# A change to a kernel

A Trainium2 kernel in Tile. Each change is traced through the code before it is run; then its result is given, and at the end why.

## The inputs

From the reference program:

~~~python
D_MODEL = 1024
BATCH = 1
SEQ = 512
DEPTH = 2
N_EVEN = (DEPTH + 1) // 2
N_ODD = DEPTH // 2
A_CHUNK = 128
A_GROUPS = 4
A_WIDTH = D_MODEL // 2
A_GROUP_DIM = A_WIDTH // A_GROUPS
B_HEADS = 8
B_NOPE = 64
B_ROPE = 32
B_VDIM = 64
B_Q_RANK = 384
B_KV_RANK = 256
B_BLOCK = 128
B_WIDTH = B_HEADS * B_VDIM
ROPE_THETA = 10000.0
EVEN_IN = 2 * A_WIDTH + B_Q_RANK + B_KV_RANK + B_ROPE
C_HEADS = 4
C_DK = D_MODEL // 2 // C_HEADS
C_DV = D_MODEL // C_HEADS
C_GATE_RANK = 16
C_GATE_TAU = 16.0
C_CHUNK = 64
ODD_IN = 2 * C_HEADS * C_DK + 2 * C_HEADS * C_DV + C_GATE_RANK
D_FF = 4 * D_MODEL
ALPHA = (2.0 * DEPTH) ** 0.25
BETA = (8.0 * DEPTH) ** -0.25
LN_EPS = 1e-5
kernel_name = "hybrid_gmlp_mla_gla_deepnorm"
_drawn_inputs = setup_inputs
def setup_inputs(seed: int = 0) -> dict:
    key = jax.random.key(seed)
    ks = jax.random.split(key, 26)
    def nrm(k, shape, scale):
        return jax.random.normal(k, shape, jnp.float32) * scale
    def gain(k, shape):
        return 1.0 + nrm(k, shape, 0.02)
    d = D_MODEL
    return {
        "x": nrm(ks[0], (BATCH, SEQ, d), 1.0),
        "positions": jnp.broadcast_to(jnp.arange(SEQ, dtype=jnp.int32), (BATCH, SEQ)),
        "ln1_g": gain(ks[1], (DEPTH, d)),
        "ln1_b": nrm(ks[2], (DEPTH, d), 0.02),
        "ln2_g": gain(ks[3], (DEPTH, d)),
        "ln2_b": nrm(ks[4], (DEPTH, d), 0.02),
        "w_in_even": nrm(ks[5], (N_EVEN, d, EVEN_IN), d ** -0.5),
        "a_w_s": nrm(ks[6], (N_EVEN, A_GROUPS, A_CHUNK, A_CHUNK), A_CHUNK ** -0.5),
        "a_b_s": 1.0 + nrm(ks[7], (N_EVEN, A_GROUPS, A_CHUNK), 0.1),
        "a_ln_g": gain(ks[8], (N_EVEN, A_GROUPS, A_GROUP_DIM)),
        "a_ln_b": nrm(ks[9], (N_EVEN, A_GROUPS, A_GROUP_DIM), 0.02),
        "b_q_norm": gain(ks[10], (N_EVEN, B_Q_RANK)),
        "b_kv_norm": gain(ks[11], (N_EVEN, B_KV_RANK)),
        "b_w_uq": nrm(ks[12], (N_EVEN, B_Q_RANK, B_HEADS * (B_NOPE + B_ROPE)), B_Q_RANK ** -0.5),
        "b_w_ukv": nrm(ks[13], (N_EVEN, B_KV_RANK, B_HEADS * (B_NOPE + B_VDIM)), B_KV_RANK ** -0.5),
        "w_out_even": nrm(ks[14], (N_EVEN, A_WIDTH + B_WIDTH, d), BETA * (A_WIDTH + B_WIDTH) ** -0.5),
        "w_in_odd": nrm(ks[15], (N_ODD, d, ODD_IN), d ** -0.5),
        "c_w_gate": nrm(ks[16], (N_ODD, C_GATE_RANK, C_HEADS * C_DK), C_GATE_RANK ** -0.5),
        "c_b_gate": nrm(ks[17], (N_ODD, C_HEADS * C_DK), 0.1),
        "c_ln_g": gain(ks[18], (N_ODD, C_DV)),
        "c_ln_b": nrm(ks[19], (N_ODD, C_DV), 0.02),
        "w_out_odd": nrm(ks[20], (N_ODD, C_HEADS * C_DV, d), BETA * (C_HEADS * C_DV) ** -0.5),
        "w_ff1": nrm(ks[21], (DEPTH, d, D_FF), d ** -0.5),
        "w_ff2": nrm(ks[22], (DEPTH, D_FF, d), BETA * D_FF ** -0.5),
    }
def setup_inputs(seed=0):
    import zlib
    import numpy as np
    out = dict(_drawn_inputs(seed))
    spreads = {}
    factors = {'a_b_s': 3.214,
     'a_ln_g': 34.892,
     'a_ln_b': 31.459,
     'b_q_norm': 8.0,
     'b_kv_norm': 8.0,
     'c_b_gate': 6.236,
     'c_ln_g': 26.301,
     'c_ln_b': 25.96}
    for name, (base, spread) in spreads.items():
        noise = np.random.default_rng([zlib.crc32(name.encode()), seed]).standard_normal(out[name].shape)
        drawn = base * np.exp(spread * noise) if base else spread * noise
        out[name] = __import__('jax').numpy.asarray(drawn.astype(out[name].dtype))
    for name, factor in factors.items():
        out[name] = (out[name] * factor).astype(out[name].dtype)
    return out
~~~

## The kernel

This version passes the check below. Parts that the changes do not touch are left out, as marked.

~~~python
import itertools
import math
from collections import deque
from contextlib import ExitStack
import numpy as np
import concourse.bass as bass
import concourse.tile as tile
from concourse import mybir
from concourse._compat import with_exitstack
F32 = mybir.dt.float32
F32R = mybir.dt.float32r
I32 = mybir.dt.int32
# ... lines 13 to 15 left out
P = 128
D = 1024
S = 512
NT = S // P
KD = D // P
DFF = 4 * D
# ... lines 22 to 38 left out
WG = 1024
def two_pi_parts():
    rest, parts = 2.0 * math.pi, []
    for _ in range(3):
# ... lines 43 to 45 left out
        parts.append(c)
        rest -= c
    return parts + [float(np.float32(rest))]
class Fill:
# ... lines 50 to 53 left out
    def add(self, gen, w):
        self.q.append(gen)
        self.left += w
        return gen
    def _step(self):
        try:
            c = next(self.q[0])
# ... lines 61 to 79 left out
def trunk(ctx: ExitStack, tc: tile.TileContext, a: dict, out: bass.AP):
    nc = tc.nc
    ctx.enter_context(tc.manual_schedule(engines={mybir.EngineType.PE}))
    const = ctx.enter_context(tc.tile_pool(name="const", bufs=1))
    wp = ctx.enter_context(tc.tile_pool(name="wp", bufs=8))
    sm = ctx.enter_context(tc.tile_pool(name="sm", bufs=6))
    ps = ctx.enter_context(tc.tile_pool(name="ps", bufs=1, space=bass.MemoryType.PSUM))
    XH = const.tile([P, KD, S], F32R, name="XH")
    XL = const.tile([P, KD, S], F32R, name="XL")
# ... lines 89 to 95 left out
    cycle = itertools.cycle(["mm", "sc", "mm", "sc", "mm", "o"])
    def bank(name, tag=None):
        tag = tag or next(cycle)
        return ps.tile([P, 512], F32, tag=tag, name=name, bufs=BANKS[tag])
    def granule(src, kb, cols, pool=wp, raw=None):
        n = kb * cols
        if raw is None:
            raw = wp.tile([P, WG], F32, tag="raw", name="raw", bufs=3)
        hi = pool.tile([P, WG], F32R, tag="whi", name="whi")
        lo = pool.tile([P, WG], F32R, tag="wlo", name="wlo")
        nc.sync.dma_start(raw[:, :n].rearrange("p (k c) -> p k c", k=kb), src.rearrange("(k p) c -> p k c", p=P))
        nc.scalar.copy(hi[:, :n], raw[:, :n])
        nc.vector.tensor_tensor(lo[:, :n], raw[:, :n], hi[:, :n].bitcast(F32), ALU.subtract)
        v = lambda x: x[:, :n].rearrange("p (k c) -> p k c", k=kb)
        return v(hi), v(lo)
    def weave(a, b, n):
        live = True
        while live:
            live = False
            for g, m in ((b, 1), (a, n)):
                for _ in range(m):
                    c = next(g, None)
                    if c is None:
                        break
                    live = True
                    yield c
    def granules(w, r0, rows, kb, cols, pool=wp):
        return [granule(w[r:r + kb * P, cols], kb, cols.stop - cols.start, pool) for r in range(r0, r0 + rows, kb * P)]
    def mm3(acc, lh, ll, rh, rl, first, last):
        nc.tensor.matmul(acc, lh, rh, start=first, stop=False)
        nc.tensor.matmul(acc, lh, rl, start=False, stop=False)
        nc.tensor.matmul(acc, ll, rh, start=False, stop=last)
    def split(hi, lo, src):
        nc.scalar.copy(hi, src)
        nc.vector.tensor_tensor(lo, src, hi.bitcast(F32), ALU.subtract)
    def rsqrt_(var, n, eps=LN_EPS):
# ... lines 132 to 135 left out
        nc.vector.tensor_scalar(v, var, eps, None, ALU.add)
        nc.vector.tensor_scalar(w, var, eps, -0.5, ALU.add, ALU.mult)
        nc.vector.tensor_scalar(y.bitcast(I32), v.bitcast(I32), -0.5, MAGIC_RSQRT, ALU.mult, ALU.add)
        for _ in range(3):
# ... lines 140 to 144 left out
            nc.vector.scalar_tensor_tensor(y, t, 1.5, y, ALU.add, ALU.mult)
        return y
    def tb(t):
        return slice(t * P, (t + 1) * P)
    def to_xT(src, k0, nk, t):
        for k in range(0, nk, 4):
            m = min(4, nk - k)
            pt = bank("xt", "tp")
            for j in range(m):
                nc.tensor.transpose(pt[:, j * P:(j + 1) * P], src[:, (k + j) * P:(k + j + 1) * P], ident)
            split(XH[:, k0 + k:k0 + k + m, tb(t)], XL[:, k0 + k:k0 + k + m, tb(t)],
                  pt[:, :m * P].rearrange("p (k c) -> p k c", k=m))
# ... lines 157 to 159 left out
    def new_stats():
        return [sm.tile([P, 2, 6], F32, tag="st", name="st", bufs=8) for _ in range(NT)]
    def add_cols(t, cols, acc, first, stats=()):
        x = XN[:, t, cols]
        nc.vector.scalar_tensor_tensor(x, x, ALPHA if first else 1.0, acc, ALU.mult, ALU.add)
        n = (cols.stop - cols.start) // max(1, len(stats))
        for i, st in enumerate(stats):
            nc.vector.bn_stats(st, x[:, i * n:(i + 1) * n])
    def add_half(t, n, acc, first, stats):
        add_cols(t, slice(n * 512, (n + 1) * 512), acc, first, [stats[t][:, n]] if stats else ())
    def ln_block(t, stats):
# ... lines 171 to 173 left out
        nc.vector.scalar_tensor_tensor(x, x, mv[:, 0:1], LG, ALU.subtract, ALU.mult)
        rs = rsqrt_(mv[:, 1:2], 1)
        nc.vector.scalar_tensor_tensor(x, x, rs, LB, ALU.mult, ALU.add)
    def ln_store(t, stats):
# ... lines 178 to 183 left out
        nc.vector.tensor_scalar(w, mv[:, 1:2], LN_EPS, -0.5, ALU.add, ALU.mult)
        for c in (slice(0, 512), slice(512, D)):
            nc.vector.scalar_tensor_tensor(x[:, c], x[:, c], mv[:, 0:1], LG[:, c], ALU.subtract, ALU.mult)
        nc.vector.reciprocal(y, q)
        nc.vector.tensor_scalar(z, y, y, w, ALU.mult, ALU.mult)
        nc.vector.scalar_tensor_tensor(rs, z, 1.5, y, ALU.add, ALU.mult)
        for c in (slice(0, 512), slice(512, D)):
            nc.vector.scalar_tensor_tensor(x[:, c], x[:, c], rs, LB[:, c], ALU.mult, ALU.add)
            nc.sync.dma_start(out[tb(t), c], x[:, c])
    def norms(mm, stats, bt=None):
        for t in range(NT):
            mm(t, 0, 0, KD)
            yield
# ... lines 197 to 200 left out
            ln_block(t, stats[t])
            yield
    def block_T(t):
        to_xT(XN[:, t, :], 0, KD, t)
    def act_stat(acc, lh, ll, g, per, ks, last):
        for k in ks:
            wh, wl = g[k // per]
            mm3(acc, lh[k], ll[k], wh[:, k % per], wl[:, k % per], k == 0, k == last)
    def in_order():
        return tc.manual_schedule(engines={mybir.EngineType.DVE})
    def xblk(t):
        return [XH[:, k, tb(t)] for k in range(KD)], [XL[:, k, tb(t)] for k in range(KD)]
    HALF_S, HK_, GF = S // 2, KD // 2, 2 * P
    PRODUCTS = {"P1": ("A11", "B11"), "P2": ("A12", "B21"), "p3": ("s4", "B22"), "p4": ("A22", "t4"),
                "p5": ("s1", "t1"), "p6": ("s2", "t2"), "p7": ("s3", "t3")}
    ff_T = {}
    def ff(layer, hp, fp, xp, out_proj, prefetch):
        w1, w2 = a["w_ff1"][layer], a["w_ff2"][layer]
        NG = DFF // 2 // GF
        lo_t, hi_t = slice(0, HALF_S), slice(HALF_S, S)
# ... lines 221 to 259 stand in the diff
        raws, got_w = {}, {}
# ... lines 261 to 268 stand in the diff
                raws[g, m] = raw
                nc.sync.dma_start(raw.rearrange("p (k c) -> p k c", k=HK_), w1v(*BLOCK[m], g))
        def sum1(g, n):
            if n in SUM and (g, n) not in raws:
# ... lines 273 to 288 stand in the diff
        def load2(c, n, half):
            r = half * 2048 + c * GF
            raw = wp.tile([P, WG], F32, tag="raw", name="raw", bufs=3)
            nc.sync.dma_start(raw.rearrange("p (k c) -> p k c", k=2),
                              w2[r:r + GF, n * 512:(n + 1) * 512].rearrange("(k p) c -> p k c", p=P))
# ... lines 294 to 300 stand in the diff
        hq = {}
        def relu2(g, i, j, src, into=None):
            hh = hp.tile([P, 2, HALF_S], F32R, tag="hh", name="hh")
            hl = hp.tile([P, 2, HALF_S], F32R, tag="hl", name="hl")
            r = into if into is not None else fp.tile([P, S], F32, tag="q", name="r")
            f = lambda z: z.rearrange("p j t -> p (j t)")
            nc.scalar.activation(r, src, AF.Relu)
            nc.scalar.activation(f(hh), r, AF.Square)
            nc.vector.tensor_tensor(r, r, r, ALU.mult)
            nc.vector.tensor_tensor(f(hl), r, f(hh).bitcast(F32), ALU.subtract)
# ... lines 311 to 330 stand in the diff
            X = LB[:, g % 2 * 512:(g % 2 + 1) * 512]
            bk = lambda z: banks[g, z]
            hq.setdefault(g, {})
            def step(name, needs, fn):
                if name not in done and needs <= done:
                    done.add(name)
                    fn()
            def c22():
                r = fp.tile([P, S], F32, tag="q", name="c22")
                nc.vector.tensor_tensor(r, X, bk("d"), ALU.subtract)
                relu2(g, 1, 1, r, r)
            def c12():
                nc.vector.tensor_tensor(bk("c"), X, bk("c"), ALU.subtract)
                relu2(g, 0, 1, bk("c"))
            def c21():
                nc.vector.tensor_tensor(bk("d"), bk("d"), V, ALU.subtract)
                relu2(g, 1, 0, bk("d"))
            step("p1s", {"P1"}, lambda: nc.scalar.copy(V, bk("a")))
            step("V", {"p1s", "p6"}, lambda: nc.vector.tensor_tensor(V, bk("b"), V, ALU.subtract))
            step("X", {"V", "p5"}, lambda: nc.vector.tensor_tensor(X, V, bk("e"), ALU.subtract))
            step("C11", {"P2"}, lambda: relu2(g, 0, 0, bk("a")))
# ... lines 352 to 378 stand in the diff
        def upto(n, loads=None):
            while at["load"] < min(len(wseq), n + (LOADS if loads is None else loads)):
                w = wseq[at["load"]]
                at["load"] += 1
                (load2(*w[1:]) if w[0] == "w2" else load1(*w))
            while at["terms"] < min(len(wseq), n):
                w = wseq[at["terms"]]
                i = at["terms"]
# ... lines 387 to 411 stand in the diff
                st = sm.tile([P, 4, 6], F32, tag="st", name="st", bufs=8)
# ... lines 413 to 424 stand in the diff
            stats, accs = new_stats(), {}
# ... lines 426 to 432 stand in the diff
                pass
        (close_final if layer == DEPTH - 1 else close_blocks)()
        return got
    def even_mixer(mp):
        w_in = a["w_in_even"][0]
        KT = XN[:B_QK].rearrange("p t (h s) -> p (t h) s", s=S)
        V = mp.tile([P, NT, B_HEADS, B_VDIM], F32, name="V")
        UT = mp.tile([P, 4, S], F32, name="UT")
        GQ = mp.tile([P, 640], F32, name="GQ")
        AG, AB, CM = LG[:, :A_WIDTH], LG[:, A_WIDTH:], LB[:, 512:]
        BS = GQ[:, :512].rearrange("p (g t) -> p g t", g=A_GROUPS)
        WST = mp.tile([P, A_GROUPS, P], F32, name="WST")
        POSI = mp.tile([P, NT], I32, name="POSI")
        POS = mp.tile([P, NT], F32, name="POS")
        INV = mp.tile([P, HALF], F32, name="INV")
        ANG = mp.tile([P, NT, HALF], F32, name="ANG")
        KR_ = mp.tile([P, NT, HALF], F32, name="KRD")
        SIN = mp.tile([P, NT, HALF], F32, name="SIN")
        COS = mp.tile([P, NT, HALF], F32, name="COS")
# ... lines 452 to 457 left out
        gkv = [granule(w_in[r:r + 2 * P, c0 + 384:c0 + 672], 2, 288, raw=UT[:, 0:2].rearrange("p f s -> p (f s)") if r == 6 * P else None)
# ... lines 459 to 465 left out
        def angles():
# ... lines 467 to 469 left out
            nc.vector.tensor_scalar(KR_, ANG, 1.0 / (2.0 * math.pi), MAGIC_ROUND, ALU.mult, ALU.add)
            nc.vector.tensor_scalar(KR_, KR_, -MAGIC_ROUND, None, ALU.add)
            for c in two_pi_parts():
                nc.vector.scalar_tensor_tensor(ANG, KR_, -c, ANG, ALU.mult, ALU.add)
# ... lines 474 to 476 left out
            nc.vector.tensor_scalar(ANG, ANG, -1.0, math.pi / 2.0, ALU.mult, ALU.add)
            nc.scalar.activation(COS, ANG, AF.Sin)
        def rope(dst, src, t, h):
            x = src.rearrange("p h (two d) -> p h two d", two=2)
# ... lines 481 to 487 left out
            nc.vector.tensor_tensor(o[:, :, 0], m1[:, :h, 0], m2[:, :h, 1], ALU.subtract)
            nc.vector.tensor_tensor(o[:, :, 1], m1[:, :h, 1], m2[:, :h, 0], ALU.add)
        chs = [mp.tile([P, 5, P], F32R, tag="ch", name="ch", bufs=NT) for _ in range(NT)]
        cls = [mp.tile([P, 5, P], F32R, tag="cl", name="cl", bufs=NT) for _ in range(NT)]
        cns, krs = {}, []
        def latent(t, g, k0, nk, n):
            acc = bank("c", "mm")
# ... lines 495 to 500 left out
            nc.vector.scalar_tensor_tensor(cn[:, :r], acc[:, :r], rs, GQ[:, k0 * P:k0 * P + r], ALU.mult, ALU.mult)
            if k0:
                kr = mp.tile([P, 1, B_ROPE], F32, tag="kr", name="kr", bufs=NT)
                rope(kr, acc[:, r:n].unsqueeze(1), t, 1)
                krs.append(kr)
            cns[t, k0] = cn
        def latent_T(t, k0, nk):
            pt = bank("ct", "tp")
            cn = cns.pop((t, k0))
            for j in range(nk):
                nc.tensor.transpose(pt[:, j * P:(j + 1) * P], cn[:, j * P:(j + 1) * P], ident)
            split(chs[t][:, k0:k0 + nk], cls[t][:, k0:k0 + nk], pt[:, :nk * P].rearrange("p (k c) -> p k c", k=nk))
# ... lines 513 to 516 left out
        def gelu2(dst, x):
            g = mp.tile([P, S], F32, tag="gl", name="gl", bufs=2)
            nc.scalar.activation(g, x, AF.Square, scale=math.sqrt(0.044715))
            nc.vector.scalar_tensor_tensor(g, g, 1.0, x, ALU.add, ALU.mult)
            nc.scalar.activation(g, g, AF.Tanh, scale=math.sqrt(2.0 / math.pi))
            nc.vector.scalar_tensor_tensor(dst, g, 1.0, x, ALU.add, ALU.mult)
        def u_gen(f, g):
            acc = bank("u", "mm")
            jc = slice(f % 2 * P, (f % 2 + 1) * P)
            for k in range(KD):
                wh, wl = g[k // 4]
                mm3(acc, wh[:, k % 4, jc], wl[:, k % 4, jc], XH[:, k], XL[:, k], k == 0, k == KD - 1)
                if k == KD - 1:
                    gelu2(UT[:, f], acc)
                yield 0.64
        vgs, ybs = {}, {}
        def v_gen(t, g):
            acc = bank("v", "mm")
            xh, xl = xblk(t)
            for k in range(KD):
                act_stat(acc, xh, xl, g, 2, [k], KD - 1)
                if k == KD - 1:
                    v_norm(t, acc)
                yield 0.64
        def v_norm(t, acc):
# ... lines 542 to 549 left out
            for i in range(A_GROUPS):
                ag = AG[:, i * P:(i + 1) * P]
                ab = AB[:, i * P:(i + 1) * P]
                nc.vector.scalar_tensor_tensor(vg[:, i], vg[:, i], mv[:, i, 0:1], ag, ALU.subtract, ALU.mult)
                nc.vector.scalar_tensor_tensor(vg[:, i], vg[:, i], rs[:, i:i + 1], ab, ALU.mult, ALU.add)
            vgs[t] = vg
        def mix(t):
            acc = bank("mix", "mm")
# ... lines 558 to 560 left out
            nc.vector.tensor_tensor(ya, acc.rearrange("p (g t) -> p g t", g=A_GROUPS), BS, ALU.add)
            nc.vector.scalar_tensor_tensor(ya, UT[:, :, tb(t)], 0.5, ya, ALU.mult, ALU.mult)
            split(XH[:, 0:4, tb(t)], XL[:, 0:4, tb(t)], ya)
        def y_T(t):
            to_xT(ybs[t], 4, 4, t)
        def mix_gen(t):
            mix(t)
            yield 0.9
        def yT_gen(t):
            y_T(t)
            yield 0.45
        qns, kns, qts = {}, {}, {}
        def kv_gen(t):
            kn = kns[t] = mp.tile([P, B_HEADS, B_QK], F32, tag="kn", name="kn", bufs=1)
            nc.gpsimd.tensor_copy(kn[:, :, B_NOPE:], krs[t].broadcast_to([P, B_HEADS, B_ROPE]))
            for n in range(2):
                acc = bank("kv", "mm")
                wh, wl = ukv[n]
                for k in range(2):
                    mm3(acc, chs[t][:, 3 + k], cls[t][:, 3 + k], wh[:, k], wl[:, k], k == 0, k == 1)
                av = acc.rearrange("p (h d) -> p h d", h=4)
                nc.scalar.copy(kn[:, 4 * n:4 * n + 4, :B_NOPE], av[:, :, :B_NOPE])
                nc.vector.tensor_copy(V[:, t, 4 * n:4 * n + 4, :], av[:, :, B_NOPE:])
                yield 1.28
        def q_gen(t):
            qn = qns[t] = mp.tile([P, B_HEADS, B_QK], F32, tag="qn", name="qn", bufs=1)
            for n in range(2):
                acc = bank("q", "mm")
                for k in range(3):
                    wh, wl = uq[n][k // 2]
                    mm3(acc[:, :384], chs[t][:, k], cls[t][:, k], wh[:, k % 2], wl[:, k % 2], k == 0, k == 2)
                av = acc[:, :384].rearrange("p (h d) -> p h d", h=4)
                nc.scalar.copy(qn[:, 4 * n:4 * n + 4, :B_NOPE], av[:, :, :B_NOPE])
                rope(qn[:, 4 * n:4 * n + 4, B_NOPE:], av[:, :, B_NOPE:], t, 4)
                yield 1.44
        def head_T(dst, src):
            for n in range(2):
                pt = bank("qkt", "tp")
                for j in range(4):
                    nc.tensor.transpose(pt[:B_QK, j * P:(j + 1) * P], src[:, 4 * n + j, :], ident)
                nc.scalar.copy(dst[:, 4 * n:4 * n + 4, :], pt[:B_QK].rearrange("p (k c) -> p k c", k=4))
                yield 0.43
        def kT_gen(t):
            yield from head_T(KT[:, :, tb(t)], kns[t])
        def qT_gen(t):
            qt = qts[t] = mp.tile([P, B_HEADS, P], F32, tag="qt", name="qt", bufs=3)
            yield from head_T(qt[:B_QK], qns[t])
        prs, pTs, os, dens = {}, {}, {}, {}
        def scores(t, h):
# ... lines 610 to 612 left out
            sc = bank("sc", "sc")
            nc.tensor.matmul(sc[:, :N], qts[t][:B_QK, h, :], KT[:, h, :N], start=True, stop=True)
            pr = prs[t, h] = mp.tile([P, S], F32, tag="pr", name="pr", bufs=3)
            mx = sm.tile([P, 1], F32, tag="mx", name="mx")
            nc.vector.tensor_tensor_reduce(pr[:, :N], sc[:, :N], CM[:, S - N:], scale=B_QK ** -0.5, scalar=-3.0e38,
                                           op0=ALU.add, op1=ALU.max, accum_out=mx)
            nc.vector.tensor_scalar(mx, mx, -1.0, None, ALU.mult)
            nc.scalar.activation(pr[:, :N], pr[:, :N], AF.Exp, bias=mx, accum_out=dens[t][:, h:h + 1])
        def probs_T(t, h):
            N = (t + 1) * P
            pr = prs.pop((t, h))
            pt = bank("pt", "tp")
            for j in range(t + 1):
                nc.tensor.transpose(pt[:, j * P:(j + 1) * P], pr[:, j * P:(j + 1) * P], ident)
            pT = pTs[t, h] = mp.tile([P, S], F32, tag="pT", name="pT", bufs=2)
            nc.scalar.copy(pT[:, :N], pt[:, :N])
        def weighted(t, h):
            if h == 0:
                os[t] = bank("o", "o").rearrange("p (h d) -> p h d", h=B_HEADS)
            pT = pTs.pop((t, h))
# ... lines 633 to 641 left out
        def heads_of(t):
            return itertools.chain(kT_gen(t), qT_gen(t))
        idle = mp.tile([P, P], F32, tag="cn", name="idle", bufs=3)
        nc.vector.memset(idle, 0.0)
        def warm(n):
            acc = bank("warm", "o")
# ... lines 648 to 662 left out
        gq = granules(w_in, 0, D, 2, slice(c0, c0 + 384))
# ... lines 664 to 670 left out
        gu = {0: granules(w_in, 0, D, 4, slice(0, 256))}
        ukv = [granule(a["b_w_ukv"][0][:, n * 512:(n + 1) * 512], 2, 512) for n in range(2)]
        uq = [[granule(a["b_w_uq"][0][k0 * P:(k0 + nk) * P, n * 384:(n + 1) * 384], nk, 384)
               for k0, nk in ((0, 2), (2, 1))] for n in range(2)]
# ... lines 675 to 751 left out
    def out_proj_even(left):
        mix, y_T, gs0, accs = left
# ... lines 754 to 762 left out
    def odd_mixer(mp, v0_granules):
# ... lines 764 to 776 left out
        def nat_gen(dst, c0, n, ts, g, gated):
            for t in ts:
                acc = bank("vg", "sc")
                xh, xl = xblk(t)
                d = dst[:, t, n * 512:(n + 1) * 512]
                for k in range(KD):
# ... lines 783 to 789 left out
                    if k == KD - 1:
                        done.add((gated, t, n))
                    yield 0.64
        def nat(dst, c0, n, gated=False, ts=range(NT), g=None):
            g = g or granules(w_in, 0, D, 2, slice(c0 + n * 512, c0 + (n + 1) * 512))
            yield from nat_gen(dst, c0, n, ts, g, gated)
        qks = {}
        def qk_gen(h):
            kq = qks[h] = mp.tile([P, 2 * S + 2 * WIDE[0]], F32, tag="kq", name="kq", bufs=2)
            for dst, c0, scale in ((kq[:, S:2 * S], h * P, C_DK ** -0.5), (kq[:, :S], HK + h * P, 1.0)):
                wh, wl = granule(w_in[:, c0:c0 + P], KD, P)
                acc = bank("qk", "sc")
                for k in range(KD):
                    mm3(acc, wh[:, k], wl[:, k], XH[:, k], XL[:, k], k == 0, k == KD - 1)
                    if k == KD - 1:
                        nc.scalar.mul(dst, acc, scale)
                    yield 0.64
        bs = {}
        def gates(wz):
            es = []
            for h in range(C_HEADS):
                lg = bank("lg", ("mm", "mm", "mm", "o")[h])
                nc.tensor.matmul(lg, wz[:, h * P:(h + 1) * P], wz[:, S:], start=True, stop=True)
                e = mp.tile([P, S], F32, tag="b", name="b", bufs=C_HEADS)
                la = mp.tile([P, S], F32, tag=("at", "qb", "kh", "at")[h], name="la", bufs=3)
                nc.scalar.activation(e, lg, AF.Abs, bias=BG[:, h:h + 1])
                nc.vector.tensor_scalar(la, lg, BG[:, h:h + 1], 0.0, ALU.add, ALU.min)
                nc.scalar.activation(e, e, AF.Exp, scale=-1.0)
                es.append((e, la))
            for h, (e, la) in enumerate(es):
                nc.scalar.activation(e, e, AF.Ln, bias=1.0)
                nc.vector.tensor_tensor(la, la, e, ALU.subtract)
                nc.vector.tensor_tensor_scan(e, RST, la, 0.0, ALU.mult, ALU.add)
# ... lines 823 to 825 left out
        def chunk_steps(h):
            kq, b = qks[h], bs[h]
            k_, q = kq[:, :S], kq[:, S:2 * S]
            at = mp.tile([P, NT, P], F32, tag="at", name="at", bufs=3)
            nc.gpsimd.memset(at, 0.0)
            pd = bank("pd", "tp")
            for c in range(NT):
                nc.tensor.matmul(pd[:, tb(c)], k_[:, tb(c)], q[:, tb(c)], start=True, stop=True)
            def prepare(H):
                nb = S // (2 * H)
                v4 = lambda z: z.rearrange("p (n two k) -> p n two k", two=2, k=H)
                bm = v4(b)[:, :, 0, H - 1:H].broadcast_to([P, nb, H])
                e = mp.tile([P, S], F32, tag="e", name="e", bufs=3)
                nc.vector.tensor_tensor(v4(e)[:, :, 0], bm, v4(b)[:, :, 0], ALU.subtract)
                nc.vector.tensor_tensor(v4(e)[:, :, 1], v4(b)[:, :, 1], bm, ALU.subtract)
                nc.scalar.activation(e, e, AF.Exp, scale=SC)
                x = mp.tile([P, S], F32, tag="xl", name="xl", bufs=2)
                src = kq[:, :2 * (S + H)].rearrange("p (two r) -> p two r", two=2)[:, :, :S]
                src = src.rearrange("p two (n m) -> p n two m", m=2 * H)[:, :, :, :H]
                nc.vector.tensor_tensor(v4(x), v4(e), src, ALU.mult)
                return x
            def multiply(H, x):
# ... lines 848 to 856 left out
                pl = bank("pl", "tp")
# ... lines 858 to 867 left out
            for H in WIDE + NARROW:
                x = prepare(H)
                yield
# ... lines 871 to 873 left out
            qb = mp.tile([P, S], F32, tag="qb", name="qb", bufs=3)
            e = mp.tile([P, S], F32, tag="e", name="e", bufs=3)
# ... lines 876 to 880 left out
            e2 = mp.tile([P, S], F32, tag="e", name="e2", bufs=3)
            nc.vector.tensor_tensor(c4(e2), bl.broadcast_to([P, NT, P]), c4(b), ALU.subtract)
            nc.scalar.activation(e2, e2, AF.Exp, scale=SC)
            nc.vector.tensor_tensor(e2, e2, k_, ALU.mult)
            yield
            multiply(*prev)
            yield
            pt = bank("kh", "tp")
            for c in range(NT - 1):
                nc.tensor.transpose(pt[:, tb(c)], e2[:, tb(c)], ident)
            kh = mp.tile([P, NT, P], F32, tag="kh", name="kh", bufs=3)
            nc.scalar.copy(kh[:, :NT - 1].rearrange("p c d -> p (c d)"), pt[:, :(NT - 1) * P])
            heads[h] = (at, qb, kh, ebl)
        def head_out(h, tag="mm"):
            at, qb, kh, ebl = heads[h]
            hv = slice(h * C_DV, (h + 1) * C_DV)
            st = None
            for c2 in range(0, NT, 2):
                op = bank("o1", tag).rearrange("p (c d) -> p c d", c=2)
                bst = sm.tile([P, 2, 6], F32, tag="bs", name="bs")
                mv = sm.tile([P, 2, 2], F32, tag="mv2", name="mv2")
                for c in (c2, c2 + 1):
                    o = op[:, c - c2]
                    sn = None
                    if c < NT - 1:
                        u = bank("su", "o")[:, :C_DV]
# ... lines 907 to 910 left out
                        else:
                            nc.vector.scalar_tensor_tensor(sn, st, ebl[:, c:c + 1], u, ALU.mult, ALU.add)
# ... lines 913 to 918 left out
                    yield 1.28 if 0 < c < NT - 1 else 0.85
# ... lines 920 to 927 left out
                nc.vector.tensor_tensor(z, z, bc(CB), ALU.add)
                while (True, c2 + 1, h // 2) not in done:
                    yield 0.0
# ... lines 931 to 933 left out
        for _ in range(2 * KD):
            next(v0)
        block_T(NT - 1)
        for _ in range(KD):
            next(v0)
# ... lines 939 to 944 left out
        mraw = wp.tile([P, WG], F32, tag="raw", name="mraw", bufs=3)
# ... lines 946 to 949 left out
        zraw = wp.tile([P, WG], F32, tag="raw", name="zraw", bufs=3)[:, :KD * C_GATE_RANK]
        zraw = zraw.rearrange("p (k c) -> p k c", k=KD)
        zw = wp.tile([P, WG], F32R, tag="whi", name="zw")[:, :3 * KD * R2]
        zw = zw.rearrange("p (k r two c) -> p k r two c", k=KD, r=3, two=2)
        wz = wp.tile([P, WG], F32R, tag="wlo", name="wz")[:3 * R2]
        shp = [P, KD, 3, C_GATE_RANK]
        nc.sync.dma_start(zraw, w_in[:, o_zg:].rearrange("(k p) c -> p k c", p=P))
        nc.scalar.copy(zw[:, :, :, 0], zraw.unsqueeze(2).broadcast_to(shp))
        nc.vector.tensor_tensor(zw[:, :, :, 1], zraw.unsqueeze(2).broadcast_to(shp), zw[:, :, :, 0].bitcast(F32), ALU.subtract)
        nc.scalar.copy(wz[:, :S], WGR)
        nc.vector.tensor_tensor(wz[2 * R2:, :S], WGR[2 * R2:], wz[2 * R2:, :S].bitcast(F32), ALU.subtract)
        acc = bank("zg", "sc")[:3 * R2]
        for k in range(KD):
            for x in (XH, XL):
                nc.tensor.matmul(acc, zw[:, k].rearrange("p r two c -> p (r two c)"), x[:, k],
                                 start=k == 0 and x is XH, stop=k == KD - 1 and x is XL)
        nc.scalar.copy(wz[:, S:], acc)
        nc.vector.tensor_tensor(wz[R2:2 * R2, S:], acc[R2:2 * R2], wz[R2:2 * R2, S:].bitcast(F32), ALU.subtract)
        fill.add(qk_gen(0), 10.2)
# ... lines 969 to 973 left out
        fill.add(v0, 5.1)
        fill.add(qk[1], 10.2)
        fill.add(nat(V, 2 * HK, 1), 20.5)
        fill.add(qk[2], 10.2)
        fill.add(nat(G, 2 * HK + HV, 0, True), 20.5)
        ho0 = fill.add(weave(qk[3], head_out(0), 4), 14.5)
        g1w = weave(g1, head_out(1), 4)
        fill.add(g1w, 24.8)
        fill.run(2.5)
        for h in range(C_HEADS):
# ... lines 984 to 987 left out
            for _ in chunk_steps(h):
                fill.run(SLOT)
        for _ in weave(g1w, head_out(2), 3):
            pass
        return head_out, G
    def out_proj_odd(left):
        head_out, G = left
        w = a["w_out_odd"][0]
        gs = [granules(w, 0, D, 2, slice(n * 512, (n + 1) * 512)) for n in range(2)]
        stats = new_stats()
        accs = {}
        def y_T(t, h0, nh):
            to_xT(G[:, t, h0 * C_DV:(h0 + nh) * C_DV], 2 * h0, 2 * nh, t)
        def part(t, n):
            acc = bank("op", "mm")
            for k in range(4):
                act_stat(acc, *xblk(t), gs[n], 2, [k], KD - 1)
                yield 0.64
            accs[t, n] = acc, 4
        def early():
            y_T(0, 0, 2)
            yield 0.43
            y_T(1, 0, 2)
            yield 0.43
            yield from part(0, 0)
            y_T(2, 0, 2)
            yield 0.43
            y_T(3, 0, 2)
            yield 0.43
            yield from part(1, 0)
            yield from part(0, 1)
        for _ in weave(early(), head_out(3, "sc"), 2):
            pass
        load_ln(a["ln1_g"][1], a["ln1_b"][1])
        steps = out_steps(gs, stats, accs)
        with in_order():
            y_T(0, 2, 2)
            y_T(1, 2, 2)
            next(steps)
            y_T(2, 2, 2)
            y_T(3, 2, 2)
        return steps
    v0_cols = 2 * C_HEADS * C_DK
    load_v0 = lambda: granules(a["w_in_odd"][0], 0, D, 2, slice(v0_cols, v0_cols + 512))
    with tc.tile_pool(name="m0", bufs=1) as mp:
        left = even_mixer(mp)
        with in_order():
            steps = out_proj_even(left)
    with (tc.tile_pool(name="h0", bufs=8) as hp, tc.tile_pool(name="f0", bufs=6) as fp,
          tc.tile_pool(name="x0", bufs=1) as xp, in_order()):
        v0 = ff(0, hp, fp, xp, steps, load_v0)
    with tc.tile_pool(name="m1", bufs=1) as mp:
        steps = out_proj_odd(odd_mixer(mp, v0))
    with (tc.tile_pool(name="h1", bufs=8) as hp, tc.tile_pool(name="f1", bufs=6) as fp,
          tc.tile_pool(name="x1", bufs=1) as xp, in_order()):
        ff(1, hp, fp, xp, steps, None)
def shape_constants():
    i = np.arange(P)
    causal = np.zeros((P, S), np.float32)
    causal[:, S - P:] = np.where(i[None, :] <= i[:, None], 0.0, NEG)
    masks = np.zeros((P, 5, P), np.float32)
    s, t = i[:, None], i[None, :]
    masks[:, 0] = (s // WIDE[-1] < t // WIDE[-1]) | (s == t)
    for n, H in enumerate(NARROW):
        masks[:, n + 1] = (s // (2 * H) == t // (2 * H)) & (s % (2 * H) < H) & (t % (2 * H) >= H)
    reset = np.ones(S, np.float32)
    reset[::P] = 0.0
    inv = (ROPE_THETA ** (-np.arange(HALF, dtype=np.float64) / HALF)).astype(np.float32)
    return {"c_ident": np.eye(P, dtype=np.float32), "c_causal": causal, "c_masks": masks.reshape(P, 5 * P), "c_reset": reset, "c_inv": inv}
_INS = ["x", "positions", "ln1_g", "ln1_b", "ln2_g", "ln2_b", "w_in_even", "a_w_s", "a_b_s", "a_ln_g", "a_ln_b",
        "b_q_norm", "b_kv_norm", "b_w_uq", "b_w_ukv", "w_out_even", "w_in_odd", "c_w_gate", "c_b_gate", "c_ln_g",
        "c_ln_b", "w_out_odd", "w_ff1", "w_ff2"]
def kernel(**inputs):
    import concourse.bacc as bacc
    from concourse.bass_utils import run_bass_kernel_spmd
    nc = bacc.Bacc("TRN2", target_bir_lowering=False, num_devices=1, dynamic_dma_scratch_size=1024)
    arrays, args = {}, {}
# ... lines 1065 to 1069 left out
    out = nc.dram_tensor("out_0", (1, S, D), F32, kind="ExternalOutput").ap()
# ... lines 1071 to 1074 left out
~~~

## The check

Each version is built for the chip and then run in the instruction-level simulator with its race detector on. The run must end, and the outputs must be finite and agree with the reference within bounds. A version can fail by a data race, a semaphore race, a deadlock, NaN or inf, wrong values, a read of memory that it has not written, or a refusal by the build. The simulator fills memory that was never written with NaN and refuses most reads of bytes that still belong to an earlier tile. Tile gives a tile its slot at its first write; tiles of one tag take their slots in the order in which the code first writes them, while other ready work may be reordered; a deadlock over slots is found when the kernel is built. The race detector takes semaphore waits and drains, with what follows from them, as order. Queue order serves between TensorE's matmuls and transposes, except in the row-tile case below; on another engine it does not order a compute instruction's write after an earlier compute instruction's read, whatever the distance. It also counts as data races, when nothing orders them, two engines on one PSUM bank and 32-partition quadrant, reads included; two matmuls from different row tiles of one tiling mode into one bank and quadrant; and two Pool instructions in which different Q7 cores both read or both write the same 16 partitions, the cores being counted from each operand's start partition. A wait on an engine's compute instruction covers its earlier compute instructions. Most reads of SBUF or PSUM bytes last written under another tensor's name are refused, padding included.

## Change 1, to the kernel above

~~~diff
--- before.py
+++ after.py
@@ -221,39 +221,44 @@
         lo_k, hi_k = slice(0, HK_), slice(HK_, KD)
         ops = {"A11": (XH[:, lo_k, lo_t], XL[:, lo_k, lo_t]), "A12": (XH[:, hi_k, lo_t], XL[:, hi_k, lo_t]),
                "A22": (XH[:, hi_k, hi_t], XL[:, hi_k, hi_t]), "s1": (XH[:, lo_k, hi_t], XL[:, lo_k, hi_t])}
-        for n in ("s2", "s3", "s4"):
-            ops[n] = (xp.tile([P, HK_, HALF_S], F32R, tag=n + "h", name="sh"),
-                      xp.tile([P, HK_, HALF_S], F32R, tag=n + "l", name="sl"))
         xr = {}
-        def operand(n, t, src):
+        a21 = (XH[:, lo_k, hi_t], XL[:, lo_k, hi_t])
+        ops["A21"] = a21
+        def operand(n, t, src, which=(0, 1)):
             h, l = (z[:, :, (t % 2) * P:(t % 2 + 1) * P] for z in ops[n])
-            split(h, l, src)
+            src = src.rearrange("p (k c) -> p k c", k=HK_)
+            if 0 in which:
+                nc.scalar.copy(h, src)
+            if 1 in which:
+                nc.vector.tensor_tensor(l, src, h.bitcast(F32), ALU.subtract)
         def x_T(t):
-            v = lambda z: z.rearrange("p (k c) -> p k c", k=HK_)
-            pts = []
+            if t < 2:
+                xs = [fp.tile([P, S], F32, tag="q", name="xr") for _ in range(2)]
+            else:
+                xs = xp.tile([P, WG], F32, tag="cr", name="xr2", bufs=4)
+                xs = [xs[:, :S], xs[:, S:]]
             for h in range(2):
                 pt = bank("xt", "tp")
                 for j in range(HK_):
                     nc.tensor.transpose(pt[:, tb(j)], XN[:, t, (h * HK_ + j) * P:(h * HK_ + j + 1) * P], ident)
-                pts.append(pt)
-            if t < 2:
-                for h, pt in enumerate(pts):
-                    xr[t, h] = fp.tile([P, S], F32, tag="q", name="xr")
-                    nc.scalar.copy(xr[t, h], pt)
-                    operand(("A11", "A12")[h], t, v(pt))
-                return
-            s1, s2 = (fp.tile([P, S], F32, tag="q", name="sx") for _ in range(2))
-            s3, s4 = xr[t - 2, 0], xr[t - 2, 1]
-            nc.vector.tensor_tensor(s3, s3, pts[0], ALU.subtract)
-            nc.scalar.copy(s1, pts[1])
-            nc.vector.tensor_tensor(s1, s1, pts[0], ALU.subtract)
-            nc.vector.tensor_tensor(s2, s3, pts[1], ALU.add)
-            operand("s1", t, v(s1))
-            operand("s3", t, v(s3))
-            nc.vector.tensor_tensor(s4, s2, s4, ALU.subtract)
-            operand("s2", t, v(s2))
-            operand("s4", t, v(s4))
-            operand("A22", t, v(pts[1]))
+                xr[t, h] = xs[h]
+                nc.scalar.copy(xs[h], pt)
+                operand(f"A{1 + t // 2}{1 + h}", t, xs[h], (0, 1) if t < 2 else (0,))
+        def x_lo(t):
+            for h in range(2):
+                operand(f"A{1 + t // 2}{1 + h}", t, xr[t, h], (1,))
+        def x_sums():
+            for n in ("s2", "s3", "s4"):
+                ops[n] = (xp.tile([P, HK_, HALF_S], F32R, tag=n + "h", name="sh"),
+                          xp.tile([P, HK_, HALF_S], F32R, tag=n + "l", name="sl"))
+            for n, x, y, op in (("s3", (0, 0), (2, 0), ALU.subtract), ("s1", (2, 1), (2, 0), ALU.subtract),
+                                ("s2", (0, 0), (2, 1), ALU.add), ("s4", (2, 1), (0, 1), ALU.subtract)):
+                for t in range(2):
+                    i, j = xr[x[0] + t, x[1]], xr[y[0] + t, y[1]]
+                    to = i if n == "s3" else j
+                    nc.vector.tensor_tensor(to, i, j, op)
+                    operand(n, t, to)
+                yield
         ff_T["now"] = x_T
         w1v = lambda i, j, g: w1[i * 512:(i + 1) * 512, j * 2048 + g * GF:j * 2048 + (g + 1) * GF].rearrange(
             "(k p) c -> p k c", p=P)
@@ -261,8 +266,8 @@
         BLOCK = {"B11": (0, 0), "B12": (0, 1), "B22": (1, 1), "B21": (1, 0)}
         SUM = {"t1": ("B11", "B12"), "t3": ("B12", "B22"), "t2": ("t1", "B22"), "t4": ("t2", "B21")}
         def load1(g, n):
-            for m in {"B11": ("B11", "B12"), "B21": ("B21",), "t1" if g < 2 else "B22": ("B22",)}.get(n, ()):
-                if g < 2 and m in ("B21", "B22"):
+            for m in (n,) if g == 0 else {"B11": ("B11", "B12"), "B21": ("B21",), "B22": ("B22",)}.get(n, ()):
+                if g == 0 and m != "B22":
                     raw = wp.tile([P, WG], F32, tag="raw", name="raw", bufs=3)
                 else:
                     raw = xp.tile([P, WG], F32, tag="cr", name="cr", bufs=4)
@@ -273,16 +278,22 @@
                 x, y = SUM[n]
                 raws[g, n] = raws[g, x]
                 nc.vector.tensor_tensor(raws[g, n], raws[g, x], raws[g, y], ALU.add)
-        def terms1(g, n, early):
+        def pair(spare=None):
+            if spare is not None:
+                return [xp.tile([P, WG], F32R, tag=t, name="ws", **({"bufs": 4} if t == "cr" else {})) for t in spare]
+            return wp.tile([P, WG], F32R, tag="whi", name="whi"), wp.tile([P, WG], F32R, tag="wlo", name="wlo")
+        EARLY = {"B11": ("s2h", "s2l"), "B21": ("s3h", "s3l"), "B12": ("s4h", "s4l")}
+        LAST = [("s4h", "s4l"), ("s3h", "s3l"), ("s2h", "s2l"), ("cr", "cr")]
+        def terms1(g, n):
             sum1(g, n)
             raw = raws[g, n]
-            if early:
+            if (g, n) == (0, "B22"):
                 his = [hp.tile([P, HK_, P], F32R, tag="hh", name="wh") for _ in range(2)]
                 los = [hp.tile([P, HK_, P], F32R, tag="hl", name="wl") for _ in range(2)]
                 for j in range(2):
                     split(his[j], los[j], raw.rearrange("p (k c) -> p k c", k=HK_)[:, :, tb(j)])
             else:
-                hi, lo = wp.tile([P, WG], F32R, tag="whi", name="whi"), wp.tile([P, WG], F32R, tag="wlo", name="wlo")
+                hi, lo = pair(EARLY[n] if g == 0 else None)
                 split(hi, lo, raw)
                 his, los = ([z.rearrange("p (k c) -> p k c", k=HK_)[:, :, tb(j)] for j in range(2)] for z in (hi, lo))
             got_w[g, n] = his, los
@@ -294,7 +305,7 @@
             raws["w2", c, n, half] = raw
         def terms2(c, n, half):
             raw = raws.pop(("w2", c, n, half))
-            hi, lo = wp.tile([P, WG], F32R, tag="whi", name="whi"), wp.tile([P, WG], F32R, tag="wlo", name="wlo")
+            hi, lo = pair(LAST[(c - NG + 2) * 2 + half] if c >= NG - 2 and n == 1 else None)
             split(hi, lo, raw)
             v = lambda x: x.rearrange("p (k c) -> p k c", k=2)
             got_w["w2", c, n, half] = v(hi), v(lo)
@@ -311,20 +322,29 @@
             hq[g][i, j] = hh, hl
         banks, state = {}, {}
         RELEASED = {"P1": "a", "P2": "a", "p3": "c", "p4": "d", "p5": "e", "p6": "b", "p7": "d"}
+        def mul(acc, op, w, first):
+            xh, xl = ops[op]
+            his, los = w
+            for j in range(2):
+                d = acc[:, j * HALF_S:(j + 1) * HALF_S]
+                for k in range(HK_):
+                    for i, (l, r) in enumerate(((his[j][:, k], xh[:, k]), (his[j][:, k], xl[:, k]), (los[j][:, k], xh[:, k]))):
+                        nc.tensor.matmul(d, l, r, start=first and j == k == i == 0, stop=j == 1 and k == HK_ - 1 and i == 2,
+                                         skip_group_check=True)
+        def plain(i, j, k):
+            hq.setdefault(0, {})
+            if k == 0:
+                banks[0, i, j] = bank("f1")
+            mul(banks[0, i, j], f"A{i + 1}{k + 1}", got_w[0, f"B{k + 1}{j + 1}"], k == 0)
+            if k == 1:
+                relu2(0, i, j, banks[0, i, j])
         def product(g, n):
             first = (g, RELEASED[n]) not in banks
             if first:
                 banks[g, RELEASED[n]] = bank("f1")
             acc = banks[g, RELEASED[n]]
             op, w = PRODUCTS[n]
-            xh, xl = ops[op]
-            his, los = got_w.pop((g, w))
-            for j in range(2):
-                d = acc[:, j * HALF_S:(j + 1) * HALF_S]
-                for k in range(HK_):
-                    for i, (l, r) in enumerate(((his[j][:, k], xh[:, k]), (his[j][:, k], xl[:, k]), (los[j][:, k], xh[:, k]))):
-                        nc.tensor.matmul(d, l, r, start=first and j == k == i == 0, stop=j == 1 and k == HK_ - 1 and i == 2,
-                                         skip_group_check=True)
+            mul(acc, op, got_w.pop((g, w)), first)
             done = state.setdefault(g, set())
             done.add(n)
             V = LG[:, g % 2 * 512:(g % 2 + 1) * 512]
@@ -352,27 +372,30 @@
             step("C22", {"X", "p7"}, c22)
             step("C12", {"X", "p3"}, c12)
             step("C21", {"V", "C22", "p4"}, c21)
-        def ff2_mm(c, t, n, acc, k0, k1):
+        def ff2_half(c, n, t):
+            acc = bank("f2")
             i, tc_ = t // 2, slice(t % 2 * P, (t % 2 + 1) * P)
-            for k in range(k0, k1):
+            for k in range(4):
                 hh, hl = hq[c][i, k // 2]
                 wh, wl = got_w["w2", c, n, k // 2]
                 mm3(acc, hh[:, k % 2, tc_], hl[:, k % 2, tc_], wh[:, k % 2], wl[:, k % 2], k == 0, k == 3)
-        def ff2_half(c, n, t):
-            acc = bank("f2")
-            ff2_mm(c, t, n, acc, 0, 4)
             add_half(t, n, acc, c == 0, None)
-        FIRST = ("P1", "P2", "p5", "p7", "p6", "p3", "p4")
         LATER = ("P1", "p3", "p5", "p7", "p6", "P2", "p4")
-        slots = [(g, n) for n in FIRST[:2] for g in range(2)] + [(g, n) for g in range(2) for n in FIRST[2:]]
-        wseq = [(g, n) for n in ("B11", "B21") for g in range(2)]
-        wseq += [(g, n) for g in range(2) for n in ("t1", "t3", "t2", "B22", "t4")]
-        for c in range(NG):
-            slots += [("w2", c, n, t) for n in range(2) for t in range(NT)] if c < NG - 1 else []
-            wseq += [("w2", c, n, h) for n in range(2) for h in range(2)]
-            if c + 2 < NG:
-                slots += [(c + 2, n) for n in LATER]
-                wseq += [(c + 2, n) for n in ("B11", "B22", "t1", "t3", "t2", "B21", "t4")]
+        slots, wseq = [], []
+        def put_group(g):
+            slots.extend((g, n) for n in LATER)
+            wseq.extend((g, n) for n in ("B11", "B22", "t1", "t3", "t2", "B21", "t4"))
+        def put_chunk(c):
+            slots.extend(("w2", c, n, t) for n in range(2) for t in range(NT))
+            wseq.extend(("w2", c, n, h) for n in range(2) for h in range(2))
+        wseq += [(0, n) for n in ("B11", "B21", "B12", "B22")]
+        put_chunk(0)
+        put_group(1)
+        for c in range(1, NG - 2):
+            put_group(c + 1)
+            put_chunk(c)
+        put_group(NG - 1)
+        wseq += [("w2", c, n, h) for n in range(2) for c in (NG - 2, NG - 1) for h in range(2)]
         place = {w: i for i, w in enumerate(wseq)}
         at = {"load": 0, "terms": 0}
         LOADS, TERMS = 6, 6
@@ -387,25 +410,41 @@
                 at["terms"] += 1
                 if i + 1 < at["load"] and wseq[i + 1][0] != "w2":
                     sum1(*wseq[i + 1])
-                (terms2(*w[1:]) if w[0] == "w2" else terms1(*w, i < 4))
+                (terms2(*w[1:]) if w[0] == "w2" else terms1(*w))
         todo = 0
         for _ in out_proj:
             todo += 1
             upto(min(todo, 4), 2)
+        for n, (i, j, k) in enumerate(itertools.product(range(2), repeat=3)):
+            upto(4 + max(0, n - 1))
+            plain(i, j, k)
+            if n == 1:
+                x_T(NT - 1)
+                x_lo(NT - 2)
+                x_lo(NT - 1)
+        sums = x_sums()
         for i, s in enumerate(slots):
             if s[0] == "w2":
                 need = max(place["w2", s[1], s[2], 1], place["w2", s[1], s[2], 0])
-                upto(min(need + 1 + TERMS, need + 1 + 2 * (s[3] + 1)))
+                if s[1] == 0:
+                    next(sums, None)
+                    upto(max(need + 1, 8 + i // 2))
+                else:
+                    upto(min(need + 1 + TERMS, need + 1 + 2 * (s[3] + 1)))
                 ff2_half(s[1], s[2], s[3])
                 continue
-            upto(place[s[0], PRODUCTS[s[1]][1]] + 1 + (TERMS if i > 3 else i))
+            upto(place[s[0], PRODUCTS[s[1]][1]] + 1 + min(TERMS, 2 + s[0]))
             product(*s)
-            if i == 0:
-                x_T(NT - 1)
         upto(len(wseq))
         load_ln(a["ln2_g"][layer], a["ln2_b"][layer])
         got = prefetch() if prefetch else None
-        c = NG - 1
+        def close_mm(t, n, acc, o, m, k0, k1):
+            i, tc_ = t // 2, slice(t % 2 * P, (t % 2 + 1) * P)
+            for k in range(k0, k1):
+                c = NG - 2 + k // 4
+                hh, hl = hq[c][i, k // 2 % 2]
+                wh, wl = got_w["w2", c, n, k // 2 % 2]
+                mm3(acc, hh[:, k % 2, tc_], hl[:, k % 2, tc_], wh[:, k % 2, o:o + m], wl[:, k % 2, o:o + m], k == 0, k == KD - 1)
         def close_final():
             for t in range(NT):
                 last = t == NT - 1
@@ -413,12 +452,7 @@
                 for cols in (slice(0, 512), slice(512, 768), slice(768, D)) if last else (slice(0, 512), slice(512, D)):
                     m = cols.stop - cols.start
                     acc = bank("f2")[:, :m]
-                    i, tc_ = t // 2, slice(t % 2 * P, (t % 2 + 1) * P)
-                    n, o = cols.start // 512, cols.start % 512
-                    for k in range(4):
-                        hh, hl = hq[c][i, k // 2]
-                        wh, wl = got_w["w2", c, n, k // 2]
-                        mm3(acc, hh[:, k % 2, tc_], hl[:, k % 2, tc_], wh[:, k % 2, o:o + m], wl[:, k % 2, o:o + m], k == 0, k == 3)
+                    close_mm(t, cols.start // 512, acc, cols.start % 512, m, 0, KD)
                     add_cols(t, cols, acc, False, [st[:, i] for i in range(cols.start // 256, cols.stop // 256)])
                 ln_store(t, st)
         def close_blocks():
@@ -426,7 +460,7 @@
             def mm(t, n, k0, k1):
                 if k0 == 0:
                     accs[n] = bank("f2")
-                ff2_mm(c, t, n, accs[n], k0 // 2, k1 // 2)
+                close_mm(t, n, accs[n], 0, 512, k0, k1)
                 if k1 == KD:
                     add_half(t, n, accs[n], False, stats)
             for _ in norms(mm, stats):
~~~

### Trace

1. The diff, in order.
 - Operands: `s2`, `s3`, `s4` are allocated later. `A21` aliases the `s1` region of XH/XL. `x_T` keeps raw copies, in `fp` tag `q` for t<2 and in `xp` tag `cr` (bufs=4) for t>=2. `x_lo` and the generator `x_sums` are new.
 - `load1`: only group 0's B11, B21 and B12 use `raw`. Everything else uses `cr`.
 - `pair`, `EARLY`, `LAST`: weight splits may go into tags `s2h` to `s4l` and `cr`. Group 0's B22 goes into `hh`/`hl`.
 - `terms2` uses `LAST`. `mul` and `plain` give eight ordinary products for group 0.
 - `ff2_half` is inlined, `slots` and `wseq` are reordered, and a driver loop of plain products is added.
 - `close_mm` accumulates chunks 6 and 7 in one bank, over k=0..7.

2. Group 0 algebra. `itertools.product` gives (i,j,k) with k fastest. `plain` starts a bank at k=0, adds at k=1, then calls relu2. A_ik·B_kj is correct for C_ij. `mul` sets start only on the bank's first matmul, which clears the 2 KiB bank's bits. The second 256-column half then finds clear bits and overwrites. Closed.

3. Are A21 bytes ready for n=5 and n=4? `x_T(3)` writes XH through `operand(..., (0,))`, and `x_lo(2)`, `x_lo(3)` write XL. All come at n==1, while (1,0,0) is n=4. `x_sums` overwrites the region with s1 only after n=7. The code order is sound and the dependencies are tracked.

4. EARLY tiles. `[P, WG]` F32R is 4096 bytes, and `[P, HK_, HALF_S]` is 4·256·4 = 4096 bytes under the same tag. The first s tiles need B11, B21 and B12 to finish, by n=7 at the latest, before `x_sums` writes. No cycle there.

5. Tag `q`, bufs=6. Four xr tiles (t=0,1, two halves) stay live until `x_sums`. The plain relu2 calls at n=1,3,5,7 each take one short-lived tile. Two slots remain and they come from a free pool, so they can turn over.

6. Tag `hh`, bufs=8. B22 takes 2, group 0 takes 4 and group 1 takes 4. The ninth needs the first `wh` freed, which happens at n=7. At the end groups 6 and 7 hold 8, and chunk 5 has been consumed before group 7. That closes.

7. Tag `cr`, bufs=4: who holds the slots, and in what order are they first written? `wseq` begins 0:(0,B11), 1:(0,B21), 2:(0,B12), 3:(0,B22), 4..7: w2 chunk 0, 8:(1,B11), 9:(1,B22), 10:(1,t1), 11:(1,t3), 12:(1,t2), 13:(1,B21), 14:(1,t4).
 - During out_proj, `upto(min(todo, 4), 2)` loads through index 3 at todo=2, and at most through 5. This gives one `cr` tile, raw(0,B22). The call of `x_T(2)` is in left-out lines. `x_lo(NT - 2)` reads `xr[2, h]`, so it must come before n==1, and it takes one `cr` tile, xr2.
 - At n=0, `upto(4 + max(0, n - 1))` is `upto(4)` with LOADS=6, so `while at["load"] < min(len(wseq), n + ...)` loads indices up to 9. Index 8 is `load1(1, "B11")`, whose map gives ("B11","B12"). With g=1 both take `cr`. Index 9 is `load1(1, "B22")`, again `cr`.
 - At n=1, `x_T(NT - 1)` takes another `cr`, xr3.
 This gives six first writes: raw(0,B22), xr2, (1,B11), (1,B12), (1,B22) and xr3. The place of xr2 among the early ones does not change the count.

8. Which of those are free when xr3 needs a slot? raw(0,B22) is released by terms index 3, and (1,B22) takes that slot. The four slots then hold xr2, (1,B11), (1,B12) and (1,B22).
 - xr2 is read and rewritten by `x_sums`, emitted after all eight plain products.
 - (1,B11) becomes t1, t2 and t4 in place (`raws[g, n] = raws[g, x]`), last used at index 14.
 - (1,B12) becomes t3 in place, at index 11.
 - (1,B22) is last read by the t2 sum, at index 12.
 Every one of these last accesses involves a VectorE add or subtract emitted after n==1. At n=1, `upto(4)` has issued terms only up to index 3.

9. Can VectorE reach them? ff runs inside `in_order()`, which is `manual_schedule(engines={DVE})`, so VectorE keeps code order. `x_lo(NT - 1)` at n==1 puts a subtract that reads `xr[3, h]` in the VectorE queue. That subtract needs the ScalarE copy `nc.scalar.copy(xs[h], pt)`, which needs xr3's slot. The slot needs VectorE work queued behind that subtract. The Trainium skill's PSUM page (PSUM — Partial Sum Buffer) calls the VectorE queue strict FIFO, so later adds cannot pass it. The cycle is closed.

10. Could a different order save it, with xr3 getting its slot before (1,B22)? Tiles of one tag are first written in code order, so that is excluded. Even then (1,B22) would wait for `x_sums`, while `upto(10)` at n=7 emits terms index 9, whose VectorE split reads (1,B22) before `x_sums`. That is another cycle. Five tiles (xr2, xr3, B11, B12, B22) must live together in four slots.

11. Remaining places. `close_mm` indexes c=6+k//4 and hq[c][i, k//2%2], matching the 4·128 rows of each chunk. `LAST` indices (c-6)*2+half run 0..3. The `("cr","cr")` pair comes from two tiles with bufs=4, after the last group's raws. Nothing wrong there.

12. The slot cycle over `cr` does not depend on timing, and it is met while slots are assigned at build, before any numbers exist. No other fault was found. The forecast is a deadlock over slots.

Verdict before the run: it deadlocks (chance of passing: 6 in 100).

### Result

The version deadlocked.

~~~text
DeadlockException: Deadlock detected!
Tile raw_2471 (needed by I-2472, InstDMACopy from kernel.py::303) is waiting for a slot of tag 'raw' (without tag= or offset=, a tile's tag is its name) of pool 'wp' (bufs=3); all of that tag's slots are held by raw_2278, raw_2311, raw_2469.
Tile xr2_2535 (needed by I-2541, InstTensorCopy from kernel.py::245) is waiting for a slot of tag 'cr' of pool 'x0' (bufs=4); all of that tag's slots are held by cr_2473, cr_2475, cr_2477, xr2_2429.
If the tiles on a line above must be live at the same time, raise bufs= for their tag or give some of them another tag.
  line 1105, in kernel: with tile.TileContext(nc) as tc:
~~~

## Trying a fix

Steps 7 to 10 found this fault: `xr2_2535` is block 3's copy, and `cr_2473`, `cr_2475`, `cr_2477` and `xr2_2429` are (1,B11), (1,B12), (1,B22) and block 2's copy. The wait of `raw_2471` follows from it. A repair must postpone loads and the index 9 split.

~~~diff
--- before.py
+++ after.py
@@ -417,5 +417,5 @@
             upto(min(todo, 4), 2)
         for n, (i, j, k) in enumerate(itertools.product(range(2), repeat=3)):
-            upto(4 + max(0, n - 1))
+            upto(min(9, 4 + max(0, n - 1)), 4)
             plain(i, j, k)
             if n == 1:
~~~

At n=0 and n=1 loads now stop before index 8, so block 3's copy takes the slot of raw(0,B22). (1,B11) and (1,B12) fill the other two; (1,B22) waits for `x_sums`. The cap of 9 keeps its split out of the plain products: it comes at slot 4, after the fourth `next(sums, None)`. No space is added. The remaining risk is a fault in left-out lines, or one that the build's stop hid; the printed slot counts close. Chance of passing: 83 in 100.

The patched version passed the check.

The patched version passes, though it was not run on a chip; the patch cures the fault for the check. The cap and the lookahead of 4 were not tested apart. Given up: the plain products' deeper lookahead and the early index 9 split. "A repair must postpone loads" is too strict: block 3's copy written before those loads, with the index 9 split still postponed, or a fifth slot if space allows, might serve as well; neither was run. "takes the slot of raw(0,B22)" need not hold: block 3's copy is the third `cr` tile, so it finds a free slot even while raw(0,B22) is held.

## Why change 1 failed

The rule that decides is the check's: tiles of one tag take slots in the code order of their first writes, and `in_order()` keeps VectorE in code order, so none of the four holders can be released before `x_lo(NT - 1)`, which itself waits for block 3's copy. Before the change, `x_T` took no `cr` tile, and the first two groups put only B11 and B12 there: four tiles for four slots.

On a chip. The build stops while the instructions are being ordered, so no program exists and nothing reaches a chip.

On a chip. The build stops while the instructions are being ordered, so no program exists and nothing reaches a chip.

The trace in hindsight. The forecast was right. Two side remarks are off, without effect on it: step 3 names n=5 as a reader of `A21`, but (1,0,1) reads `A22`, and `A21` is read at n=4 and n=6; and step 1 says that `ff2_half` is inlined, while `ff2_mm` was folded into `ff2_half`. Steps 7 to 9 decided it, and they hold. Step 7 left the place of `x_T(2)` to unprinted lines; the message settles it, as `xr2_2429` already holds a slot. Step 10's second cycle, through terms index 9, recounts correctly but was not run alone; the cap `min(9, ...)` in the patched version removes that order. Its "must live together in four slots" holds for the failing code's order only: the patched version passes with four. The trace did not follow tag `raw`, whose waiting tile the message also lists.

To carry over. When a change puts long-lived tiles under a tag shared with prefetched loads, list that tag's first writes in code order up to each wait, including how far the lookahead constant runs. Then check that, for each new tile beyond the free slots, a holder of its own can finish without the new tile: none of that holder's accesses may depend on the new tile, or stand, on an engine kept in code order, behind an access that does.
